# A change to a kernel

A Trainium2 kernel in Tile. Each change is traced through the code before it is run; then its result is given, and at the end why.

## The inputs

From the reference program:

~~~python
D_MODEL = 1024
BATCH = 1
SEQ = 1024
DEPTH = 1
D_RNN = D_MODEL
RNN_HEADS = 8
RNN_BLOCK = D_RNN // RNN_HEADS
RNN_CONV = 4
RG_C = 8.0
ATT_HEADS = 8
HEAD_DIM = 128
ATT_WIDTH = ATT_HEADS * HEAD_DIM
Q_BLOCK = 128
D_FF = 3 * D_MODEL
FFN_CONV = 3
EPS = 1e-6
IN_SPLITS = (D_RNN, D_RNN, ATT_WIDTH, ATT_WIDTH, ATT_WIDTH, D_MODEL, D_MODEL)
D_IN = sum(IN_SPLITS)
kernel_name = "hybrid_rglru_stickbreak_adaln_convffn"
_drawn_inputs = setup_inputs
def setup_inputs(seed: int = 0) -> dict:
    key = jax.random.key(seed)
    ks = jax.random.split(key, 24)
    n = jax.random.normal
    L, D = DEPTH, D_MODEL
    u = jax.random.uniform(ks[10], (L, D_RNN), minval=0.9, maxval=0.999)
    a0 = u ** (1.0 / RG_C)
    lam = jnp.log(a0) - jnp.log1p(-a0)
    return {
        "x": n(ks[0], (BATCH, SEQ, D), jnp.float32),
        "c": n(ks[1], (BATCH, D), jnp.float32),
        "ada_w": n(ks[2], (L, D, 6 * D), jnp.float32) * (0.5 * D ** -0.5),
        "ada_b": n(ks[3], (L, 6 * D), jnp.float32) * 0.01,
        "norm1_g": 1.0 + 0.05 * n(ks[4], (L, D), jnp.float32),
        "w_in": n(ks[5], (L, D, D_IN), jnp.float32) * D ** -0.5,
        "conv_w": n(ks[6], (L, RNN_CONV, D_RNN), jnp.float32) * RNN_CONV ** -0.5,
        "conv_b": n(ks[7], (L, D_RNN), jnp.float32) * 0.01,
        "rg_wa": n(ks[8], (L, RNN_HEADS, RNN_BLOCK, RNN_BLOCK), jnp.float32) * RNN_BLOCK ** -0.5,
        "rg_ba": n(ks[9], (L, D_RNN), jnp.float32) * 0.01,
        "rg_wx": n(ks[11], (L, RNN_HEADS, RNN_BLOCK, RNN_BLOCK), jnp.float32) * RNN_BLOCK ** -0.5,
        "rg_bx": n(ks[12], (L, D_RNN), jnp.float32) * 0.01,
        "rg_lambda": lam.astype(jnp.float32),
        "q_norm_g": 1.0 + 0.05 * n(ks[13], (L, HEAD_DIM), jnp.float32),
        "k_norm_g": 1.0 + 0.05 * n(ks[14], (L, HEAD_DIM), jnp.float32),
        "w_out": n(ks[15], (L, D, D), jnp.float32) * D ** -0.5,
        "norm2_g": 1.0 + 0.05 * n(ks[16], (L, D), jnp.float32),
        "ffn_up": n(ks[17], (L, D, 2 * D_FF), jnp.float32) * D ** -0.5,
        "ffn_conv_w": n(ks[18], (L, FFN_CONV, 2 * D_FF), jnp.float32) * FFN_CONV ** -0.5,
        "ffn_conv_b": n(ks[19], (L, 2 * D_FF), jnp.float32) * 0.01,
        "ffn_down": n(ks[20], (L, D_FF, D), jnp.float32) * D_FF ** -0.5,
    }
def setup_inputs(seed=0):
    import zlib
    import numpy as np
    out = dict(_drawn_inputs(seed))
    spreads = {}
    factors = {'ada_b': 2.856,
     'conv_b': 5.451,
     'rg_ba': 64.0,
     'rg_bx': 25.317,
     'q_norm_g': 8.0,
     'k_norm_g': 8.0,
     'ffn_conv_b': 8.0}
    for name, (base, spread) in spreads.items():
        noise = np.random.default_rng([zlib.crc32(name.encode()), seed]).standard_normal(out[name].shape)
        drawn = base * np.exp(spread * noise) if base else spread * noise
        out[name] = __import__('jax').numpy.asarray(drawn.astype(out[name].dtype))
    for name, factor in factors.items():
        out[name] = (out[name] * factor).astype(out[name].dtype)
    return out
~~~

## The kernel

This version passes the check below. Parts that the changes do not touch are left out, as marked.

~~~python
import math
from contextlib import ExitStack
import concourse.bass as bass
import concourse.tile as tile
from concourse import mybir
from concourse._compat import with_exitstack
from concourse.masks import make_identity
F32 = mybir.dt.float32
F32R = mybir.dt.float32r
I32 = mybir.dt.int32
BF16 = mybir.dt.bfloat16
AF = mybir.ActivationFunctionType
ALU = mybir.AluOpType
P = 128
S = 1024
D = 1024
NB = D // P
H2 = 512
HEADS = 8
DFF = 3072
NF = DFF // P
NK = NF // 2
EPS = 1e-6
RG_C = 8.0
COLS = [("g1", 8), ("cb", 8), ("ba", 8), ("bx", 8), ("lam", 8), ("g2", 8), ("gq", 1), ("gk", 1), ("cw", 32),
        ("ab", 48), ("fb", 48), ("fw", 144)]
BUFS = {"raw": 2, "wh": 4, "wl": 4, "pre": 4, "beta": 3, "sg": 4}
WHOLE = (5, 7)
AHEAD = 2000
@with_exitstack
def trunk(ctx, tc, x, x_t, c, cols, ada_t, w_in, rg_w, w_out, ffn_up, ffn_down, out):
    nc = tc.nc
    out = out[0]
    mm = nc.tensor.matmul
    act = nc.scalar.activation
    tt = nc.vector.tensor_tensor
    stt = nc.vector.scalar_tensor_tensor
    tsc = nc.vector.tensor_scalar
    cst = ctx.enter_context(tc.tile_pool(name="cst", bufs=1))
    A = ctx.enter_context(tc.tile_pool(name="A", bufs=32))
    B = ctx.enter_context(tc.tile_pool(name="B", bufs=8))
    W = ctx.enter_context(tc.tile_pool(name="W", bufs=2))
    def atile(name):
        return A.tile([P, H2], F32R, tag="a", name=name)
    def btile(name):
        return B.tile([P, S], F32, tag="b", name=name)
    def lo_of(out_, full, hi_):
        return tt(out=out_, in0=full, in1=hi_.bitcast(F32), op=ALU.subtract)
    ident = cst.tile([P, P], F32, name="ident")
    make_identity(nc, ident)
    sel = W.tile([P, 4, P], F32, tag="raw", name="sel").rearrange("p k m -> p (k m)")[:, :256].rearrange("p (a b) -> p a b", a=16)
    nc.gpsimd.memset(sel, 0.0)
    nc.gpsimd.affine_select(out=sel, in_=sel, compare_op=ALU.not_equal, fill=1.0, base=0,
                            pattern=[[1, 16], [-1, 16]], channel_multiplier=0)
    selr = cst.tile([P, 16, 16], F32R, name="selr")
    nc.vector.tensor_copy(selr, sel)
    par = cst.tile([P, sum(k for _, k in COLS)], F32, name="par")
    nc.sync.dma_start(par, cols)
    mod = cst.tile([P, 48], F32, name="mod")
    first, n0 = {}, 0
    for name, k in COLS:
        first[name] = n0
        n0 += k
    def col(name, j=0, k=1):
        return par[:, first[name] + j:first[name] + j + k]
    one = ExitStack()
    pp = one.enter_context(tc.tile_pool(name="m1p", bufs=1, space=bass.MemoryType.PSUM))
    cb = one.enter_context(tc.tile_pool(name="cb", bufs=1)).tile([P, D], F32, name="cb")
    gqs = cst.tile([P, 1], F32, name="gqs")
    def rsqrt(pool, src, p, n, scale, name):
        size = max(n, P) if pool is m1 else 4
        m, r, t = (pool.tile([P, size], F32, tag=f"rs_{k}", name=f"{name}{k}", bufs=1)[:p, :n] for k in "mrt")
        y = pool.tile([P, size], I32, tag="rs_y", name=name + "y", bufs=1)[:p, :n]
        tsc(out=m, in0=src, scalar1=scale, scalar2=EPS, op0=ALU.mult, op1=ALU.add)
        tsc(out=y, in0=m.bitcast(I32), scalar1=1, scalar2=None, op0=ALU.logical_shift_right)
        tsc(out=y, in0=y, scalar1=-1.0, scalar2=float(0x5F3759DF), op0=ALU.mult, op1=ALU.add)
        cur = y.bitcast(F32)
        for _ in range(3):
            stt(out=t, in0=cur, scalar=-0.5, in1=cur, op0=ALU.mult, op1=ALU.mult)
            tt(out=t, in0=t, in1=m, op=ALU.mult)
            stt(out=r, in0=t, scalar=1.5, in1=cur, op0=ALU.add, op1=ALU.mult)
            cur = r
        return r
    hi = [[None, None] for _ in range(NB)]
    lo = [[None, None] for _ in range(NB)]
    s1 = cst.tile([P, NB], F32, name="s1")
    s2 = cst.tile([P, NB], F32, name="s2")
    sp8 = cst.tile([P, NB], F32, name="sp8")
    nsp8 = cst.tile([P, NB], F32, name="nsp8")
    m1 = one.enter_context(tc.tile_pool(name="m1", bufs=1))
    def wsplit(w, j, n, name, ahead=AHEAD, lo_eng=None):
        kk = 4 // n
        parts = []
        with tc.high_priority(offset=ahead):
            for i in range(NB // kk):
                raw = W.tile([P, kk, n * P], F32, tag="raw", name=f"{name}r{i}", bufs=2)
                for b in range(n):
                    nc.sync.dma_start(raw[:, :, b * P:(b + 1) * P], w[j + b, :, kk * i:kk * i + kk, :])
                wh = W.tile([P, kk, n * P], F32R, tag="wh", name=f"{name}h{i}", bufs=4)
                wl = W.tile([P, kk, n * P], F32R, tag="wl", name=f"{name}l{i}", bufs=4)
                nc.scalar.copy(wh, raw)
                (lo_eng or nc.vector).tensor_tensor(out=wl, in0=raw, in1=wh.bitcast(F32), op=ALU.subtract)
                parts.append((wh, wl))
        return parts
    def dot(t, n):
        stt(out=t, in0=t, scalar=1.0, in1=cb, op0=ALU.mult, op1=ALU.mult, accum_out=mod[:, n:n + 1])
    def modulate(t, n):
        dot(t, n)
        tt(out=mod[:, n:n + 1], in0=mod[:, n:n + 1], in1=col("ab", n), op=ALU.add)
    def halves(t, hf):
        return t[:, hf * H2:(hf + 1) * H2]
    def gemm(acc, parts, hi, lo, hfs, ks=range(NB)):
        for k in ks:
            wh, wl = parts[k // 4]
            for i, (w, r) in enumerate(((wh, hi), (wh, lo), (wl, hi))):
                for hf in hfs:
                    mm(acc[hf], w[:, k % 4], r[k][hf], start=(k == 0 and i == 0), stop=(k == NB - 1 and i == 2))
    ab1 = cst.tile([P, NB], F32, name="ab1")
    nc.vector.tensor_scalar_add(ab1, col("ab", 8, 8), 1.0)
    ada_rows = ada_t.rearrange("(n p) k -> n p k", p=P)
    def load_modulation(j):
        if j % 4 < 2:
            both = m1.tile([P, 2, D], F32, tag=("vh", "vl")[j % 4], name=f"ada{j}")
            sc, sh = both[:, 0], both[:, 1]
        else:
            sc, sh = (m1.tile([P, D], F32, tag=tag, name=f"ada{n}", bufs=2) for tag, n in (("al", 8 + j), ("ah", j)))
        nc.sync.dma_start(sc, ada_rows[8 + j])
        nc.sync.dma_start(sh, ada_rows[j])
        return sc, sh
    def scale_shift(j, sc, sh):
        dot(sc, 8 + j)
        dot(sh, j)
        scale_shift_of(j)
    def scale_shift_of(j):
        stt(out=s1[:, j:j + 1], in0=mod[:, 8 + j:9 + j], scalar=ab1[:, j:j + 1], in1=col("g1", j),
            op0=ALU.add, op1=ALU.mult)
        tt(out=mod[:, j:j + 1], in0=mod[:, j:j + 1], in1=col("ab", j), op=ALU.add)
    ss = cst.tile([P, NB], F32, name="ss")
    rs = cst.tile([P, 2 * NB], F32, name="rs")
    ones = m1.tile([P, P], F32, tag="rs_t", name="ones")[:1]
    nc.vector.memset(ones, 1.0)
    tu = cst.tile([P, NB], F32, name="tu")
    ts_ = cst.tile([P, NB], F32, name="ts_")
    tz = cst.tile([P, NB], F32, name="tz")
    FIRST = ((3, "acc"), (2, "z"), (6, "tp"))
    FIRST_COLS = 2 * P
    with tc.manual_schedule():
        xr = [btile(f"xr{t}") for t in range(NB)]
        raws, ada = {}, {}
        crow = m1.tile([1, D], F32, tag="ada", name="crow")
        def load_x(t):
            nc.sync.dma_start(xr[t], x[t * P:(t + 1) * P, :])
        lam = col("lam", 0, 8)
        def begin_softplus():
            act(tu, lam, AF.Abs)
            act(tu, tu, AF.Exp, scale=-1.0)
            act(rs[:, :1], tu[:, :1], AF.Sqrt)
        def spread_c():
            for hf in range(2):
                pc = pp.tile([P, H2], F32, tag=("st", "py")[hf], name=f"pc{hf}", bufs=1)
                mm(pc, ones, halves(crow, hf), start=True, stop=True)
                nc.vector.tensor_copy(halves(cb, hf), pc)
        junks = {}
        def squares(t):
            junks[t] = m1.tile([P, D], F32, tag="y", name=f"junk1_{t}", bufs=2)
            if t in (5, 7):
                stt(out=junks[t], in0=xr[t], scalar=1.0, in1=xr[t], op0=ALU.mult, op1=ALU.mult, accum_out=ss[:, t:t + 1])
            else:
                act(junks[t], xr[t], AF.Square, accum_out=ss[:, t:t + 1])
        def keep_awake(t, n):
            px = pp.tile([P, H2], F32, tag="py", name=f"aw{t}", bufs=1)
            for i in range(n):
                nc.tensor.transpose(px[:, i % 4 * P:(i % 4 + 1) * P], junks[t][:, :P], ident)
        def split_w(comp, i, htag, ltag):
            wh = (W if htag == "wh" else m1).tile([P, 4, P], F32R, tag=htag, name=f"w{comp}_0h{i}", bufs=BUFS[htag])
            wl = (W if ltag == "wl" else m1).tile([P, 4, P], F32R, tag=ltag, name=f"w{comp}_0l{i}", bufs=BUFS[ltag])
            nc.scalar.copy(wh, raws[comp, i])
            first_w.setdefault(comp, []).append((wh, wl))
        def rest_w(comp, i):
            wh, wl = first_w[comp][i]
            lo_of(wl, raws.pop((comp, i)), wh)
        def weights(comp, i, htag, ltag):
            split_w(comp, i, htag, ltag)
            rest_w(comp, i)
        def load_w(comp, i):
            rtag = "raw" if comp == 3 else "pre"
            raws[comp, i] = (W if rtag == "raw" else m1).tile([P, 4, P], F32, tag=rtag, name=f"w{comp}_0r{i}", bufs=BUFS[rtag])
            nc.sync.dma_start(raws[comp, i], w_in[comp * NB, :, 4 * i:4 * i + 4, :])
        def root(hf):
            ts4 = slice(4 * hf, 4 * hf + 4)
            m, r = rs[:, ts4], rs[:, NB + 4 * hf:NB + 4 * hf + 4]
            tsc(out=m, in0=ss[:, ts4], scalar1=1.0 / D, scalar2=EPS, op0=ALU.mult, op1=ALU.add)
            act(m, m, AF.Sqrt)
            nc.vector.reciprocal(r, m)
        def over_norm(t, sl, on_act, eng=nc.vector):
            r = rs[:, NB + t:NB + t + 1]
            if on_act:
                act(xr[t][:, sl], xr[t][:, sl], AF.Identity, scale=r)
            else:
                eng.tensor_scalar(out=xr[t][:, sl], in0=xr[t][:, sl], scalar1=r, scalar2=None, op0=ALU.mult)
        def first_cols(hf):
            for u in range(4):
                over_norm(4 * hf + u, slice(0, FIRST_COLS), u == 3)
        def other_cols(t, eng=nc.vector):
            over_norm(t, slice(FIRST_COLS, D), t % 2 == 1, eng)
        def transposed(u_):
            j, hf = u_
            px_of[u_] = pp.tile([P, H2], F32, tag=("st", "py")[hf], name=f"px{j}_{hf}", bufs=1)
            for u in range(4):
                nc.tensor.transpose(px_of[u_][:, u * P:(u + 1) * P], xr[4 * hf + u][:, j * P:(j + 1) * P], ident)
        def modulated(u_):
            j, hf = u_
            hi[j][hf] = atile(f"hh{j}_{hf}")
            hn[u_] = m1.tile([P, H2], F32, tag="prr", name=f"hn{j}_{hf}", bufs=4)
            px = px_of.pop(u_)
            for dst in (hi[j][hf], hn[u_]):
                act(dst, px, AF.Identity, bias=mod[:, j:j + 1], scale=s1[:, j:j + 1])
        def rest(u_):
            j, hf = u_
            lo[j][hf] = atile(f"hl{j}_{hf}")
            lo_of(lo[j][hf], hn.pop(u_), hi[j][hf])
        def channels(u_):
            transposed(u_)
            modulated(u_)
            rest(u_)
        def products(comp, u_):
            j, hf = u_
            wh, wl = first_w[comp][j // 4]
            for i, (w, r) in enumerate(((wh, hi), (wl, hi), (wh, lo))):
                mm(first_acc[comp][hf], w[:, j % 4], r[j][hf], start=(j == 0 and i == 0), stop=(j == NB - 1 and i == 2))
        px_of, hn, first_w = {}, {}, {}
        units = [(j, hf) for j in range(NB) for hf in range(2)]
        nc.sync.dma_start(crow, c)
        load_x(0)
        load_x(1)
        both = m1.tile([P, 2, D], F32, tag="vh", name="ada0")
        nc.sync.dma_start(both[:, 0], ada_rows[8])
        load_x(2)
        nc.sync.dma_start(both[:, 1], ada_rows[0])
        ada[0] = both[:, 0], both[:, 1]
        load_x(3)
        load_w(3, 0)
        for t in range(4, NB):
            load_x(t)
        load_w(2, 0)
        ada[1] = load_modulation(1)
        load_w(6, 0)
        ada[2] = load_modulation(2)
        for comp in (3, 2, 6):
            load_w(comp, 1)
        for j in range(3, 6):
            ada[j] = load_modulation(j)
        first_acc = {comp: [pp.tile([P, H2], F32, tag=tag, name=f"acc{comp}_0_{hf}", bufs=2) for hf in range(2)]
                     for comp, tag in FIRST}
        begin_softplus()
        spread_c()
        for t in range(4):
            squares(t)
            if t == 2:
                keep_awake(2, 8)
        scale_shift(0, *ada.pop(0))
        keep_awake(3, 5)
        root(0)
        first_cols(0)
        transposed((0, 0))
        weights(3, 0, "wh", "wl")
        squares(4)
        squares(5)
        keep_awake(4, 2)
        modulated((0, 0))
        rest((0, 0))
        squares(6)
        squares(7)
        transposed((1, 0))
        products(3, (0, 0))
        for t, k in ((5, 4), (6, 4), (7, 6)):
            keep_awake(t, k)
        split_w(2, 0, "wh", "wl")
        root(1)
        first_cols(1)
        rest_w(2, 0)
        sc, sh = ada.pop(1)
        dot(sc, 9)
        transposed((0, 1))
        modulated((0, 1))
        rest((0, 1))
        dot(sh, 1)
        scale_shift_of(1)
        for t in (4, 6):
            other_cols(t, nc.gpsimd)
        split_w(6, 0, "beta", "sg")
        rest_w(6, 0)
        for t in range(4):
            other_cols(t)
        modulated((1, 0))
        products(2, (0, 0))
        products(3, (0, 1))
        transposed((1, 1))
        products(2, (0, 1))
        rest((1, 0))
        modulated((1, 1))
        rest((1, 1))
        for hf in range(2):
            products(6, (0, hf))
        scale_shift(2, *ada.pop(2))
        for t in (5, 7):
            other_cols(t)
        for n in range(2, len(units)):
            u_ = units[n]
            if n + 2 < len(units):
                channels(units[n + 2])
            for comp, _ in FIRST:
                products(comp, u_)
            if n % 2 == 0 and n // 2 + 2 < NB:
                scale_shift(n // 2 + 2, *ada.pop(n // 2 + 2))
            elif n // 2 + 5 < NB:
                ada[n // 2 + 5] = load_modulation(n // 2 + 5)
            if n in (2, 3, 5):
                weights(*(((3, 1, "wh", "wl"), (2, 1, "wh", "wl"), (6, 1, "beta", "sg"))[n // 2 - (n == 2)]))
    nc.vector.tensor_scalar_add(ts_, tu, 2.0)
    nc.vector.reciprocal(ts_, ts_)
    tt(out=ts_, in0=ts_, in1=tu, op=ALU.mult)
    tt(out=tz, in0=ts_, in1=ts_, op=ALU.mult)
    nc.vector.memset(tu, 1.0 / 17)
    for m in (15, 13, 11, 9, 7, 5, 3, 1):
        tt(out=tu, in0=tu, in1=tz, op=ALU.mult)
        nc.vector.tensor_scalar_add(tu, tu, 1.0 / m)
    tt(out=tu, in0=tu, in1=ts_, op=ALU.mult)
    tsc(out=tz, in0=lam, scalar1=-1.0, scalar2=0.0, op0=ALU.mult, op1=ALU.max)
    stt(out=sp8, in0=tu, scalar=2.0, in1=tz, op0=ALU.mult, op1=ALU.add)
    nc.vector.tensor_scalar_mul(sp8, sp8, RG_C)
    nc.vector.tensor_scalar_mul(nsp8, sp8, -1.0)
    nc.vector.tensor_scalar_mul(gqs, col("gq"), 1.0 / math.sqrt(P))
    mix = []
    dram = ctx.enter_context(tc.tile_pool(name="dr", bufs=1, space=bass.MemoryType.DRAM))
    ybd = dram.tile([HEADS, P, S], F32, name="ybd")
    gts = dram.tile([2, D], F32, name="gts")
    rkd = dram.tile([HEADS, S], F32, name="rkd")
    x2d = dram.tile([NB, P, D], F32, name="x2d")
    yed = dram.tile([NF, P, S], F32, name="yed")
    td = dram.tile([NF, P, S], F32, name="td")
    wsd = dram.tile([8, NK, P, H2], F32, name="wsd")
    opd = dram.tile([8, NB // 2, P, 2, H2], F32, name="opd")
    def proj(comp, h, evac):
        parts = wsplit(w_in, comp * NB + h, 1, f"w{comp}_{h}") if h or comp not in first_acc else None
        for hf in range(2):
            if parts:
                acc = pp.tile([P, H2], F32, tag="acc", name=f"acc{comp}_{h}_{hf}", bufs=2)
                gemm({hf: acc}, parts, hi, lo, (hf,))
            else:
                acc = first_acc[comp][hf]
            with tc.high_priority(offset=AHEAD):
                evac(hf, acc)
    def pre(name):
        return m1.tile([P, H2], F32, tag="pre", name=name, bufs=4)
    def prr(name):
        return m1.tile([P, H2], F32R, tag="prr", name=name, bufs=4)
    def squares(st, base, hf, acc, nm):
        sh, sq, sl_ = prr(f"sh{nm}"), pre(f"sq{nm}"), prr(f"sl{nm}")
        act(sh, acc, AF.Square)
        act(sq, acc, AF.Square)
        lo_of(sl_, sq, sh)
        for s_ in (sh, sl_):
            for t in range(4):
                row = base + 4 * hf + t
                mm(st, selr[:, row], s_[:, t * P:(t + 1) * P], start=(row == 0 and s_ is sh),
                   stop=(row == 15 and s_ is sl_))
    def qk(h):
        st = pp.tile([P, H2], F32, tag="st", name=f"st{h}", bufs=1)[:16, :P]
        kg = [None, None]
        def evac_k(hf, acc):
            kg[hf] = pre(f"kg{h}_{hf}")
            act(kg[hf], acc, AF.Identity, scale=col("gk"))
            squares(st, 0, hf, acc, f"k{h}_{hf}")
        qh = B.tile([P, S], F32R, tag="b", name=f"qh{h}")
        ql = B.tile([P, S], F32R, tag="b", name=f"ql{h}")
        def evac_q(hf, acc):
            act(halves(qh, hf), acc, AF.Identity, scale=gqs)
            stt(out=halves(ql, hf), in0=acc, scalar=gqs, in1=halves(qh, hf).bitcast(F32),
                op0=ALU.mult, op1=ALU.subtract)
            squares(st, 8, hf, acc, f"q{h}_{hf}")
        proj(3, h, evac_k)
        proj(2, h, evac_q)
        with tc.high_priority(offset=AHEAD):
            r16 = rsqrt(m1, st, 16, P, 1.0 / P, f"r{h}")
            ptr = pp.tile([P, H2], F32, tag="st", name=f"rt{h}", bufs=1)[:, :16]
            nc.tensor.transpose(ptr, r16, ident[:16, :16])
            rkq = m1.tile([P, 24], F32, tag="rkq", name=f"rkq{h}", bufs=2)
            nc.vector.tensor_copy(rkq[:, 0:16], ptr)
            nc.vector.tensor_scalar_mul(rkq[:, 16:24], ptr[:, 8:16], -1.0)
            nc.sync.dma_start(rkd[h].rearrange("(t p) -> t p", p=P), r16[:NB])
            kh = B.tile([P, S], F32R, tag="b", name=f"kh{h}")
            kl = B.tile([P, S], F32R, tag="b", name=f"kl{h}")
            for hf in range(2):
                rb = m1.tile([P, H2], F32, tag="prr", name=f"rb{h}_{hf}", bufs=4)
                nc.sync.dma_start(rb, halves(rkd[h:h + 1], hf).broadcast_to((P, H2)))
                tt(out=kg[hf], in0=rb, in1=kg[hf], op=ALU.mult)
                nc.scalar.copy(halves(kh, hf), kg[hf])
                lo_of(halves(kl, hf), kg[hf], halves(kh, hf))
        return qh, ql, kh, kl, rkq
    def values(h):
        parts = wsplit(w_in, 4 * NB + h, 2, f"wv{h}")
        vh = m1.tile([P, NB, 2 * P], F32R, tag="vh", name=f"vh{h}")
        vl = m1.tile([P, NB, 2 * P], F32R, tag="vl", name=f"vl{h}")
        for tq in range(4):
            hf = tq // 2
            acc = pp.tile([P, H2], F32, tag="acc", name=f"accv{h}_{tq}", bufs=2)
            for k in range(NB):
                wh, wl = parts[k // 2]
                for t in range(2):
                    ts_ = slice((tq % 2 * 2 + t) * P, (tq % 2 * 2 + t + 1) * P)
                    for i, (r, w) in enumerate(((hi, wh), (hi, wl), (lo, wh))):
                        mm(acc[:, t * 2 * P:(t + 1) * 2 * P], r[k][hf][:, ts_], w[:, k % 2],
                           start=(k == 0 and i == 0 and t == 0),
                           stop=(k == NB - 1 and i == 2 and t == 1), skip_group_check=True)
            with tc.high_priority(offset=AHEAD):
                sl = slice(2 * tq, 2 * tq + 2)
                src = acc.rearrange("p (t d) -> p t d", t=2)
                nc.scalar.copy(vh[:, sl], src)
                lo_of(vl[:, sl], src, vh[:, sl])
        return vh, vl
    def attention(h, y, qh, ql, kh, kl, rkq, vt):
        vh, vl = vt
        d0 = (h % 2) * P
        for g in range(NB // 2):
            nslab = (2 * g + 5) // 4
            ah = [m1.tile([P, 4, 2, P], F32R, tag="ah", name=f"ah{h}_{g}_{i}", bufs=2) for i in range(nslab)]
            al = [m1.tile([P, 4, 2, P], F32R, tag="al", name=f"al{h}_{g}_{i}", bufs=2) for i in range(nslab)]
            for e in range(2):
                qb = 2 * g + e
                wd = (qb + 1) * P
                qs = slice(qb * P, (qb + 1) * P)
                right = None
                for i in range((qb + 4) // 4 - 1, -1, -1):
                    k0 = i * H2
                    n = min(H2, wd - k0)
                    last = right is None
                    z = pp.tile([P, H2], F32, tag="z", name=f"z{h}_{qb}_{i}", bufs=2)
                    mm(z[:, :n], qh[:, qs], kh[:, k0:k0 + n], start=True, stop=False)
                    mm(z[:, :n], qh[:, qs], kl[:, k0:k0 + n], start=False, stop=False)
                    mm(z[:, :n], ql[:, qs], kh[:, k0:k0 + n], start=False, stop=True)
                    beta = m1.tile([P, H2], F32, tag="beta", name=f"beta{h}_{qb}_{i}", bufs=3)
                    st = m1.tile([P, H2 + 1], F32, tag="st", name=f"stk{h}_{qb}_{i}", bufs=3)
                    act(st[:, :n], z[:, :n], AF.Sigmoid, scale=rkq[:, 16 + qb:17 + qb])
                    act(beta[:, :n], z[:, :n], AF.Sigmoid, scale=rkq[:, 8 + qb:9 + qb])
                    if last:
                        for part, fill in ((st[:, n - P:n], 1.0), (beta[:, n - P:n], 0.0)):
                            nc.gpsimd.affine_select(out=part, in_=part, compare_op=ALU.is_gt, fill=fill, base=0,
                                                    pattern=[[-1, P]], channel_multiplier=1)
                    if last:
                        nc.gpsimd.memset(st[:, n:n + 1], 1.0)
                    else:
                        nc.gpsimd.tensor_copy(st[:, n:n + 1], right)
                    rev = st[:, 0:n][:, ::-1]
                    nc.vector.tensor_tensor_scan(out=rev, data0=rev, data1=rev,
                                                 initial=1.0 if last else right,
# ... lines 457 to 460 left out
                    tp = pp.tile([P, H2], F32, tag="tp", name=f"tp{h}_{qb}_{i}", bufs=2)
# ... lines 462 to 466 left out
            ada = m1.tile([P, D], F32, tag="ada", name=f"ada{h}_{g}")
# ... lines 468 to 471 left out
            py = pp.tile([P, H2], F32, tag="py", name=f"py{h}_{g}", bufs=1)
# ... lines 473 to 480 left out
    def down_sums(slot):
        for q in range(48 * slot // 32, 48 * (slot + 1) // 32):
            k, i = divmod(q, 4)
            if i == 0:
                wds[k] = [m1.tile([P, H2], F32, tag="wd", name=f"wd{k}_{n}", bufs=4) for n in range(4)]
# ... lines 486 to 493 left out
    def gate_b(h):
        sg = []
        def evac_g(hf, acc):
            g = m1.tile([P, H2], F32, tag="sg", name=f"sg{h}_{hf}", bufs=4)
            act(g, acc, AF.Sigmoid)
            sg.append(g)
        proj(6, h, evac_g)
        return sg
    def gate_row(i):
        n = (16, 40)[i]
        ptr = pp.tile([P, H2], F32, tag="st", name=f"gt{i}p", bufs=1)[:NB, :P]
        nc.tensor.transpose(ptr, mod[:, n:n + 8], ident)
        row = m1.tile([P, P], F32, tag="rs_m", name=f"gt{i}r")[:NB]
        nc.vector.tensor_copy(row, ptr)
        nc.sync.dma_start(gts[i].rearrange("(t p) -> t p", p=P), row)
    for h in range(HEADS):
        y = m1.tile([P, S], F32, tag="y", name=f"yb{h}", bufs=2)
# ... lines 511 to 530 left out
    fps = banks.enter_context(tc.tile_pool(name="fps", bufs=2, space=bass.MemoryType.PSUM))
    def acc_tile(name):
        return fps.tile([P, S], F32, tag="acc", name=name, bufs=3)
    m3 = ctx.enter_context(tc.tile_pool(name="m3", bufs=2, side="right"))
    KO = NB // 2
    with ExitStack() as both:
        wo1 = both.enter_context(tc.tile_pool(name="wo1", bufs=1))
        gt1 = wo1.tile([P, D], F32, name="gt1", bufs=1)
        nc.sync.dma_start(gt1, gts[0:1].broadcast_to((P, D)))
        ob = {}
        def pair_tile(name):
            return wo1.tile([P, 2, H2], F32R, tag="op", name=name, bufs=6)
        def out_factors(k, step):
            def keep_parts(n, full):
                t = pair_tile(f"os{n}_{k}")
                nc.scalar.copy(t[:, 0], full)
                lo_of(t[:, 1], full, t[:, 0])
                nc.sync.dma_start(opd[n, k], t.bitcast(F32))
            if step == 0:
                ob[k] = []
                for n, (kh_, nf) in enumerate(((0, 0), (0, 1), (1, 1), (1, 0))):
                    b = wo1.tile([P, H2], F32, tag=f"ob{n}", name=f"ob{n}_{k}", bufs=1)
# ... lines 553 to 566 left out
        m2 = both.enter_context(tc.tile_pool(name="m2", bufs=2))
        def proj2(comp, h):
            parts = wsplit(w_in, comp * NB + h, 1, f"w{comp}_{h}")
            acc = acc_tile(f"acc{comp}_{h}")
            gemm([halves(acc, 0), halves(acc, 1)], parts, hi, lo, (0, 1))
            return acc
        def t2(tag, h, hf, dt=F32, bufs=2):
            return m2.tile([P, H2], dt, tag=tag, name=f"{tag}{h}_{hf}", bufs=bufs)
        order = [None]
        def act_next(*args, **kw):
            with tc.issue_after(order[0]) if order[0] is not None else ExitStack():
                order[0] = act(*args, **kw).ins
        def lru_head(h):
            acc = proj2(0, h)
            raw = m2.tile([P, 2, P], F32, tag="rg", name=f"rg{h}")
            nc.sync.dma_start(raw, rg_w[h])
            gh = m2.tile([P, 2, P], F32R, tag="rgh", name=f"rgh{h}")
            gl = m2.tile([P, 2, P], F32R, tag="rgl", name=f"rgl{h}")
# ... lines 585 to 587 left out
            with tc.high_priority(offset=AHEAD):
                for hf in range(2):
                    o = hf * H2
                    xc = t2("xc", h, hf)
                    act(xc, acc[:, o:o + H2], AF.Identity, bias=col("cb", h), scale=col("cw", 3 * NB + h))
                    for d in (1, 2, 3):
                        i0 = max(0, d - o)
# ... lines 595 to 598 left out
            for hf in range(2):
# ... lines 600 to 602 left out
                for i, (b, nm, lst) in enumerate((("ba", "r", rs), ("bx", "i", is_))):
                    pg = fps.tile([P, H2], F32, tag="px", name=f"pg{h}_{hf}_{b}", bufs=2)
# ... lines 605 to 634 left out
        def gate(comp, h, func):
            acc = proj2(comp, h)
            gs = []
            for hf in range(2):
                gs.append(t2(f"gate{comp}", h, hf))
                with tc.high_priority(offset=AHEAD):
                    act_next(gs[hf], halves(acc, hf), func)
            return gs
# ... lines 643 to 657 left out
        fps = banks.enter_context(tc.tile_pool(name="fpb", bufs=2, space=bass.MemoryType.PSUM, reuse_waits="tile"))
        def bank(b, name):
            return fps.tile([P, H2], F32, tag=f"bk{b}", name=name, bufs=1)
        def bank_tile(name, count=[0]):
            count[0] += 1
            return bank((2, 3, 0, 1, 4, 5)[(count[0] - 1) % 6], name)
        def px_tile(name, count=[0]):
            count[0] += 1
            return bank(6 + count[0] % 2, name)
# ... lines 667 to 670 left out
        by = None
        def keep_tile(tag, n, name):
            return m2.tile([P, H2], F32, tag=tag, name=name, bufs=n)
        OUT = (1, 2, 6, 5, 3, 7, 4)
        osteps = [(n, k) for n in OUT for k in range(KO)]
        oleft, oright, xs = {}, {}, {}
        x1s = [W.tile([P, H2], F32, tag="wl", name=f"x1s{k}", bufs=4) for k in range(KO)]
        x2s = [keep_tile(tag, 2, f"x2s{k}") for k, tag in enumerate(("gate1", "gate1", "gate5", "gate5"))]
        def out_left(s_):
            n, k = osteps[s_]
            full = {1: halves(mix[k], 0), 2: halves(mix[KO + k], 0), 4: halves(mix[KO + k], 1), 5: x1s[k], 6: x2s[k],
                    3: x2s[k], 7: halves(mix[k], 1)}[n]
            if n == 4:
                both_ = B.tile([P, S], F32R, tag="b", name=f"o{s_}")
                oleft[s_] = halves(both_, 0), halves(both_, 1)
            else:
                oleft[s_] = atile(f"oh{s_}"), atile(f"ol{s_}")
            nc.scalar.copy(oleft[s_][0], full)
            lo_of(oleft[s_][1], full, oleft[s_][0])
        def out_right(s_):
            if s_ < len(osteps):
                oright[s_] = pair_tile(f"or{s_}")
                nc.sync.dma_start(oright[s_].bitcast(F32), opd[osteps[s_]])
        def out_mm(s_, t):
            n, k = osteps[s_]
            (lh, ll), r = oleft[s_], oright[s_]
            for i, (a, b) in enumerate(((lh, 0), (lh, 1), (ll, 0))):
                mm({2: bz, 7: by, 4: by}.get(n, bx)[t], a[:, t * P:(t + 1) * P], r[:, b],
                   start=(n in (1, 2, 7) and k == 0 and i == 0), stop=(n in (2, 3, 4) and k == KO - 1 and i == 2),
                   skip_group_check=True)
        def x_half(t, nf):
            if (t, nf) in xs:
                return
            tags = ("xc2 xc2 xh1 xl1", "gate12 gate12 gate52 gate52", "r2 r2 i2 i2", "th2 th2 aa2 aa2")[t // 4 * 2 + nf].split()[t % 4]
            xs[t, nf] = keep_tile(tags[:-1], int(tags[-1]), f"xi{t}_{nf}")
            nc.sync.dma_start(xs[t, nf], x[t * P:(t + 1) * P, nf * H2:(nf + 1) * H2])
        def to_x(t, nf, bank_, op=ALU.add):
            a, b = (xs[t, nf], bank_) if op == ALU.subtract else (bank_, xs[t, nf])
            tt(out=xs[t, nf], in0=a, in1=b, op=op)
        ss2 = m3.tile([P, 2 * NB], F32, tag="ss2", name="ss2", bufs=1)
        def sum_done(t, nf):
            nc.sync.dma_start(x2d[t][:, nf * H2:(nf + 1) * H2], xs[t, nf])
            junk = m2.tile([P, D], BF16, tag="hs", name=f"junk2_{t}_{nf}")
            act(junk[:, :H2], xs[t, nf], AF.Square, accum_out=ss2[:, 2 * t + nf:2 * t + nf + 1])
        def roots(t0, n):
            sums_ = m3.tile([P, 4], F32, tag="ssum", name=f"ssum{t0}")[:, :n]
            both_ = ss2[:, 2 * t0:2 * (t0 + n)].rearrange("p (t f) -> p t f", f=2)
            tt(out=sums_, in0=both_[:, :, 0], in1=both_[:, :, 1], op=ALU.add)
            root = m3.tile([P, 4], F32, tag="root", name=f"root{t0}")[:, :n]
            r2 = m3.tile([P, 4], F32, tag="r2", name=f"r2_{t0}")[:, :n]
            tsc(out=sums_, in0=sums_, scalar1=1.0 / D, scalar2=EPS, op0=ALU.mult, op1=ALU.add)
            act(root, sums_, AF.Sqrt)
            nc.vector.reciprocal(r2, root)
            return {t: r2[:, t - t0:t - t0 + 1] for t in range(t0, t0 + n)}
        x2 = {}
        def over_norm(rs):
            for t, r2 in rs.items():
                x2[t] = btile(f"x2n{t}")
                act(halves(x2[t], 0), xs[t, 0], AF.Identity, scale=r2)
                tsc(out=halves(x2[t], 1), in0=xs[t, 1], scalar1=r2, scalar2=None, op0=ALU.mult)
        def x12(k):
            tt(out=x1s[k], in0=halves(mix[k], 1), in1=halves(mix[KO + k], 1), op=ALU.add)
            tt(out=x2s[k], in0=x1s[k], in1=halves(mix[k], 0), op=ALU.add)
# ... lines 734 to 745 left out
        def normed(hf, j, dsts):
            px = px_tile(f"px2{hf}_{j}")
            for u in range(4):
                nc.tensor.transpose(px[:, u * P:(u + 1) * P], x2[4 * hf + u][:, j * P:(j + 1) * P], ident)
            for dst in dsts:
                act(dst, px, AF.Identity, bias=mod[:, 24 + j:25 + j], scale=s2[:, j:j + 1])
        Bm = {n: ([None] * 4, [None] * 4) for n in range(1, 8)}
        def first_half(q):
            n, i = 1 + q // 4, q % 4
            h_, l_ = atile(f"b{n}h{i}"), atile(f"b{n}l{i}")
            hn = m3.tile([P, H2], F32, tag="hn", name=f"hn0_{q}", bufs=3)
            normed(0, q, (hn, h_))
            lo_of(l_, hn, h_)
            Bm[n][0][i], Bm[n][1][i] = h_, l_
        def in_turn(tag, name, dt, n_w, n_f, count={}):
            n = count[tag] = count.get(tag, -1) + 1
            if n % (n_w + n_f) < n_w:
                return W.tile([P, H2], dt, tag=tag, name=name, bufs=n_w)
            return F.tile([P, H2], dt, tag=tag, name=name, bufs=n_f)
        def part_tiles(f, n):
            if n == 5:
                return [F.tile([P, H2], F32R, tag=f"x1{a}", name=f"u{a}{f}_5", bufs=2) for a in "hl"]
            return [in_turn(f"w{a}", f"u{a}{f}_{n}", F32R, 4, 1) for a in "hl"]
        def split(full, h_, l_):
            nc.scalar.copy(h_, full)
            lo_of(l_, full, h_)
        EARLY = 6
        ups, ys, cs, raw, banks_of = {}, {}, {}, {}, {}
        def piece(f, row, half):
            return ffn_up[f + NF * row, :, 4 * half:4 * half + 4, :]
        def blk(t):
            return t.rearrange("p (k m) -> p k m", k=4)
        def parts_of(f, n, key):
            h_, l_ = part_tiles(f, n)
            split(raw[f, key], h_, l_)
            ups[f, n] = h_, l_
        def early_load(f, n, t):
            raw[f, n] = t
            nc.sync.dma_start(blk(t), piece(f, 0, n - 1))
        def w_raw(name):
            return W.tile([P, H2], F32, tag="raw", name=name, bufs=2)
        turns = [(f + e, n) for f in range(0, EARLY, 3) for n in (1, 2) for e in range(3)]
        def early_fetch(q):
            f, n = turns[q]
            early_load(f, n, w_raw(f"e{n}_{f}"))
# ... lines 791 to 861 left out
    H = ctx.enter_context(tc.tile_pool(name="H", bufs=24, reuse_waits="tile"))
    F = ctx.enter_context(tc.tile_pool(name="F", bufs=1, reuse_waits="tile"))
    def htile(name, dt=F32R):
        return H.tile([P, H2], dt, tag="h", name=name)
    RAWS = {"R": 3, "Q": 2, "a": 1, "d": 2}
    def load(f, key, row, half):
        raw[f, key] = F.tile([P, H2], F32, tag=f"raw{key}", name=f"{key}{f}", bufs=RAWS[key])
        nc.sync.dma_start(blk(raw[f, key]), piece(f, row, half))
    def add(f, key, row, half):
        nc.gpsimd.dma_start(blk(raw[f, key]), piece(f, row, half), accum_op=ALU.add)
    def x1(f):
        parts_of(f, 5, "R")
        add(f, "R", 0, 0)
    def x2_(f):
        parts_of(f, 6, "R")
        add(f, "R", 0, 1)
    def x3(f):
        parts_of(f, 7, "Q")
    def x4(f):
        parts_of(f, 3, "R")
    def a11(f):
        parts_of(f, 1, "Q")
        add(f, "Q", 1, 0)
    def a12(f):
        parts_of(f, 2, "a")
    def a22(f):
        parts_of(f, 4, "d")
    def load_r(f):
        load(f, "R", 1, 0)
        add(f, "R", 1, 1)
    def load_q(f):
        load(f, "Q", 0, 0)
        if f < EARLY:
            add(f, "Q", 1, 0)
    def load_a(f):
        if f >= EARLY:
            load(f, "a", 0, 1)
    def load_d(f):
        load(f, "d", 1, 1)
    def product(bank, f, n, first, last):
        w = ups.pop((f, n))
        for k in range(4):
            ks = slice(k * P, (k + 1) * P)
            for i, (a, b) in enumerate(((0, 0), (0, 1), (1, 0))):
                mm(bank, w[a][:, ks], Bm[n][b][k], start=(first and k == 0 and i == 0),
                   stop=(last and k == 3 and i == 2), skip_group_check=True)
    def early(f, n):
        if n == 1:
            banks_of[f] = bank_tile(f"e{f}"), F.tile([P, S], F32, tag="es", name=f"es{f}", bufs=3)
        bank, es = banks_of[f]
        product(bank, f, n, n == 1, n == 2)
        nc.scalar.copy(halves(es, 2 - n), bank)
        if n == 2:
            nc.sync.dma_start(yed[f], es)
# ... lines 916 to 918 left out
        def taps(i, d):
            j, y = ((f, ys[f][0]), (NF + f, ys[f][1]))[i]
            if d == 0:
                cs[f, i] = btile(f"c{j}")
                act(cs[f, i], y, AF.Identity, bias=col("fb", j), scale=col("fw", 2 * 48 + j))
            else:
                stt(out=cs[f, i][:, d:], in0=y[:, :S - d], scalar=col("fw", (2 - d) * 48 + j), in1=cs[f, i][:, d:],
                    op0=ALU.mult, op1=ALU.add)
        def gate():
            act(cs[f, 0], cs[f, 0], AF.Gelu_apprx_tanh)
        def finish():
            tt(out=cs[f, 0], in0=cs[f, 0], in1=cs[f, 1], op=ALU.mult)
            nc.sync.dma_start(td[f], cs[f, 0])
        return [[lambda: taps(0, 0), lambda: taps(0, 1)], [lambda: taps(0, 2), lambda: taps(1, 0)],
                [lambda: taps(1, 1)], [gate, lambda: taps(1, 2)], [finish]]
    def load_yg(f):
        if f < EARLY:
            begun_early[f] = btile(f"yg{f}")
            nc.sync.dma_start(begun_early[f], yed[f])
    def begin(f):
# ... lines 939 to 941 left out
        if f < EARLY:
            yg = begun_early.pop(f)
            product(bx, f, 6, True, False)
            yv = F.tile([P, S], F32, tag="es", name=f"yv{f}", bufs=3)
# ... lines 946 to 958 left out
        by = bank_tile(f"by{f}")
# ... lines 960 to 978 left out
        def total(dst, bank):
            if is_early:
                tt(out=dst, in0=bank, in1=p1, op=ALU.add)
            else:
                nc.scalar.copy(dst, bank)
        for slot, n in enumerate(order, 1):
# ... lines 985 to 1019 left out
    t4s = [F.tile([P, H2], F32, tag="raw", name=f"t4_{i}", bufs=4) for i in range(4)]
    def keep(n, i, full, tile_):
        Bm[n][0][i], Bm[n][1][i] = tile_(f"b{n}h{i}"), tile_(f"b{n}l{i}")
        split(full, Bm[n][0][i], Bm[n][1][i])
    with tc.high_priority(offset=AHEAD):
        def early_raw(q, key):
            t = F.tile([P, H2], F32, tag=f"raw{key}", name=f"e{q}", bufs=RAWS[key]) if key else w_raw(f"e{q}")
            early_load(*turns[q], t)
# ... lines 1028 to 1036 left out
    def second_half(i):
        normed(1, i, (b12[i],))
        normed(1, 4 + i, (b22[i],))
        t3[i] = m3.tile([P, H2], F32, tag="hn", name=f"t3_{i}", bufs=3)
        tt(out=t3[i], in0=b12[i], in1=b22[i], op=ALU.subtract)
        plus_parts(t2s[i], t3[i], 1, i, ALU.subtract)
        stt(out=b12[i], in0=t2s[i], scalar=-1.0, in1=b22[i], op0=ALU.mult, op1=ALU.subtract)
    def plus_parts(dst, src, n, i, op):
        for part in Bm[n]:
            tt(out=dst, in0=src, in1=part[i].bitcast(F32), op=op)
            src = dst
    def t4(i):
        plus_parts(t4s[i], t2s[i], 2, i, ALU.add)
    def early_part(q):
        if q < 2 * EARLY:
            f, n = turns[q]
            parts_of(f, n, n)
            if q == 6:
                early_load(*turns[11], F.tile([P, H2], F32, tag="rawa", name="e11", bufs=RAWS["a"]))
# ... lines 1056 to 1067 left out
    with tc.manual_schedule():
# ... lines 1069 to 1083 left out
        ORDER = (1, 2, 7, 6, 5, 3, 4)
# ... lines 1085 to 1087 left out
        at = [0, 0]
        gt2 = [F.tile([P, H2], F32, tag=f"x1{a}", name=f"gt2{a}", bufs=2) for a in "hl"]
        for hf in range(2):
            nc.sync.dma_start(gt2[hf], halves(gts[1:2], hf).broadcast_to((P, H2)))
        def act_block(k, kh_, hf):
            return td[kh_ * NK + k][:, hf * H2:(hf + 1) * H2]
        def own(name, count=[0]):
            tag, bufs = (("rawR", 3), ("rawQ", 2), ("rawd", 2))[count[0] % 3]
            count[0] += 1
            return F.tile([P, H2], F32, tag=tag, name=name, bufs=bufs)
# ... lines 1098 to 1120 left out
        def down_part(s_, side):
            n, k = steps[s_]
            dparts[s_, side] = atile(f"d{side}h{s_}"), atile(f"d{side}l{s_}")
            t = draws.pop((s_, side))
            split(t, *dparts[s_, side])
            if not side and n in (1, 7, 6):
                nc.gpsimd.dma_start(t, act_block(k, n != 1, n != 6), accum_op=ALU.add)
        def prepare(n):
            for _ in range(n):
                if at[1] == len(todo):
                    return
                while at[0] < min(at[1] + 8, len(todo)):
                    down_load(*todo[at[0]])
                    at[0] += 1
                down_part(*todo[at[1]])
                at[1] += 1
# ... lines 1137 to 1139 left out
        fps = ctx.enter_context(tc.tile_pool(name="dps", bufs=4, space=bass.MemoryType.PSUM, reuse_waits="tile"))
        later = [do for step in conv_steps(NF - 1) for do in step]
        def banks4(at, name):
            return [fps.tile([P, H2], F32, tag=f"d{b}", name=f"{name}{t}", bufs=1) for t, b in enumerate(at)]
        def x2_half(t, nf):
            xt = halves(btile(f"x3_{t}_{nf}"), 0)
            nc.sync.dma_start(xt, x2d[t][:, nf * H2:(nf + 1) * H2])
            return xt
        def store(t, nf, src):
            nc.sync.dma_start(out[t * P:(t + 1) * P, nf * H2:(nf + 1) * H2], src)
        def gated(blocks, mul=True, keep_=False):
            xts = {}
            def fetch(t, nf):
                xts[t, nf] = x2_half(t, nf)
            gate_ = [lambda b=b: tt(out=b[2], in0=b[2], in1=gt2[b[1]], op=ALU.mult) for b in blocks]
            return ([lambda b=b: fetch(*b[:2]) for b in blocks] + (gate_ if mul else []) +
                    [lambda b=b: tt(out=b[2], in0=b[2], in1=xts[b[:2]], op=ALU.add) for b in blocks] +
                    ([] if keep_ else [lambda b=b: store(*b) for b in blocks]))
        p1s, us, vs = ([htile(f"{n}s{t}", F32) for t in range(4)] for n in ("p1", "u", "v"))
        for b in range(8):
            fps.tile([P, H2], F32, tag=f"d{b}", name=f"d{b}", bufs=1)
# ... lines 1161 to 1184 left out
        def down_step(s_, t):
            n, k = steps[s_]
            bank = (by_[n] if n in by_ else bx_)[t]
            for i, (a, w) in enumerate(((0, 0), (0, 1), (1, 0))):
                mm(bank, dparts[s_, 0][a][:, t * P:(t + 1) * P], dparts[s_, 1][w],
                   start=(n in (1, 2, 7, 4) and k == 0 and i == 0), stop=(n in (2, 7, 3, 4) and k == NK - 1 and i == 2),
                   skip_group_check=True)
            if k == NK - 1:
                closed(n, t)
        LAST = 4
# ... lines 1195 to 1208 left out
def lay_out(inputs):
    import numpy as np
    def blocks(w):
        return w.reshape(NB, P, -1, P).transpose(2, 1, 0, 3)
    i = {name: np.asarray(a) for name, a in inputs.items()}
    names = {"g1": "norm1_g", "cb": "conv_b", "ba": "rg_ba", "bx": "rg_bx", "lam": "rg_lambda", "g2": "norm2_g",
             "gq": "q_norm_g", "gk": "k_norm_g", "cw": "conv_w", "ab": "ada_b", "fb": "ffn_conv_b", "fw": "ffn_conv_w"}
    x = i["x"][0]
# ... lines 1217 to 1229 left out
def kernel(**inputs):
# ... lines 1231 to 1234 left out
    for name, a in lay_out(inputs).items():
        arrays[f"in_{name}_dram"] = a
        args.append(nc.dram_tensor(f"in_{name}_dram", a.shape, mybir.dt.from_np(a.dtype), kind="ExternalInput").ap())
    args.append(nc.dram_tensor("out_0_dram", (1, S, D), F32, kind="ExternalOutput").ap())
# ... lines 1239 to 1243 left out
~~~

## The check

Each version is built for the chip and then run in the instruction-level simulator with its race detector on. The run must end, and the outputs must be finite and agree with the reference within bounds. A version can fail by a data race, a semaphore race, a deadlock, NaN or inf, wrong values, a read of memory that it has not written, or a refusal by the build. The simulator fills memory that was never written with NaN and refuses most reads of bytes that still belong to an earlier tile. Tile gives a tile its slot at its first write; tiles of one tag take their slots in the order in which the code first writes them, while other ready work may be reordered; a deadlock over slots is found when the kernel is built. The race detector takes semaphore waits and drains, with what follows from them, as order. Queue order serves between TensorE's matmuls and transposes, except in the row-tile case below; on another engine it does not order a compute instruction's write after an earlier compute instruction's read, whatever the distance. It also counts as data races, when nothing orders them, two engines on one PSUM bank and 32-partition quadrant, reads included; two matmuls from different row tiles of one tiling mode into one bank and quadrant; and two Pool instructions in which different Q7 cores both read or both write the same 16 partitions, the cores being counted from each operand's start partition. A wait on an engine's compute instruction covers its earlier compute instructions. Most reads of SBUF or PSUM bytes last written under another tensor's name are refused, padding included.

## Change 1, to the kernel above

~~~diff
--- before.py
+++ after.py
@@ -253,7 +253,7 @@
         first_acc = {comp: [pp.tile([P, H2], F32, tag=tag, name=f"acc{comp}_0_{hf}", bufs=2) for hf in range(2)]
                      for comp, tag in FIRST}
         begin_softplus()
-        spread_c()
+        nc.sync.dma_start(cb, c.broadcast_to((P, D)))
         for t in range(4):
             squares(t)
             if t == 2:
~~~

### Trace

1. The diff has one hunk. Inside `with tc.manual_schedule():`, the call `spread_c()` becomes `nc.sync.dma_start(cb, c.broadcast_to((P, D)))`.
 - It touches `cb`, a [128, 1024] F32 SBUF tile in its own pool with bufs=1.
 - It drops the PSUM tiles `pc0` (tag "st") and `pc1` (tag "py").
 - It drops the last reads of `crow` (tag "ada") and `ones` (tag "rs_t").
 - It adds one DMA on the SP queue.

2. Is the operand legal? `nc.sync.dma_start(crow, c)` fills a [1, D] tile from `c`, a (1, 1024) DRAM access. `gts[0:1].broadcast_to((P, D))` is the same form into a [P, D] tile elsewhere. The dtype is F32 on both sides, so there is no cast, and a source may repeat elements by the Trainium skill's DMA page. The destination is SBUF and names each element once. `lay_out` is partly left out, but `setup_inputs` draws `c` with the shape (BATCH, D), which is (1, 1024). Legality holds.

3. Do the values change? `spread_c` computed `ones.T @ crow` with K=1, which puts `c` in every row. The broadcast puts the same row in all 128 partitions. The values of `cb` agree.

4. What happens to the unread tiles? `crow` is still written by its DMA, and `ones` by its memset; neither is read now. The next tile of tag "ada" is `ada{h}_{g}` in attention, and the next of "rs_t" is in `rsqrt`; both only have to wait for that one write. Nothing is read unwritten here.

5. What of the PSUM tags? "py" is now first written by `aw2` from `keep_awake(2, 8)`, and "st" by `px0_0`. Both have bufs=1 and are written before being read. The transposes need `junks[2]` and `ident`, not `cb`. No fault comes from the banks.

6. Who reads `cb`, and when? `dot` has `in1=cb`. The first reader is `scale_shift(0, *ada.pop(0))`, right after `squares(0..3)`; it reads `ada[0]`, the "vh" tile, in `dot(sc, 8)` and `dot(sh, 0)`. So VectorE must wait for the new DMA's completion before these.

7. Where does the new DMA stand on the SP queue? The SP order in the block is:
 - crow, x0, x1, ada0 first half, x2, ada0 second half, x3, w3_0r0, x4..x7, w2_0r0;
 - ada1 (tag "vl"), w6_0r0, ada2 ("al"/"ah");
 - w3_0r1, w2_0r1, w6_0r1;
 - ada3, ada4, ada5;
 - then the new load of `cb`.

8. Can every load ahead of it be issued without `cb`? By tag:
 - "b": 8 of 8 slots for xr.
 - "pre": w2_0r0, w6_0r0, w2_1 and w6_1 pieces, 4 of 4.
 - "raw" (bufs 2): `sel`, w3_0r0, w3_0r1. The third needs `sel` free, and `sel` is read last by `nc.vector.tensor_copy(selr, sel)` before the block, so that closes.
 - "al"/"ah" with bufs=2: ada2 and ada3 fit.
 - j=4: `j % 4 < 2` holds, since 4 % 4 = 0, so `both = m1.tile([P, 2, D], F32, tag=("vh", "vl")[j % 4], ...)` takes "vh". Pool m1 has bufs=1, and the slot is held by `ada0`.

9. What frees `ada0`? Only its readers, `dot(sc, 8)` and `dot(sh, 0)` in `scale_shift(0)`. Those wait for `cb` by step 6, and `cb` is loaded behind ada4 on the same SP queue by step 7. The chain is: ada4 load waits for scale_shift(0); scale_shift(0) waits for the `cb` load; the `cb` load stands behind the ada4 load. That is a cycle. ada5 repeats it through "vl", held by `ada1` until `dot(sh, 1)`, which also reads `cb`.

10. Did the earlier version have the same cycle? There `cb` came from PE and VectorE out of `crow`, whose DMA is first on SP. scale_shift(0) then needed only ada0 and crow, both ahead of ada4, so the SP queue merely paused at ada4 and went on. The removed block was what kept `cb` off the tail of the SP queue.

11. Could the `cb` load overtake? The block stands under `tc.manual_schedule()`, which by its name and the code's careful placing keeps the written order on each engine. Reordering of ready work would be the only escape, and it is not shown to apply inside this block. While the ada4 load waits for its slot, SP issues nothing after it in this block's written order.

12. Weighing: values, shapes and PSUM hold; the cycle between ada4's slot and the `cb` load is certain under written order and is met before any output. The forecast is a deadlock, most likely found by the build as one over slots.

Verdict before the run: it deadlocks (chance of passing: 7 in 100).

### Result

The version deadlocked.

~~~text
DeadlockException: Deadlock detected!
Tile wv0r0_769 (needed by I-770, InstDMACopy from kernel.py::98) is waiting for a slot of tag 'raw' of pool 'W' (bufs=2); all of that tag's slots are held by w3_0r0_125, w3_0r1_142.
Tile ada4_152 (needed by I-153, InstDMACopy from kernel.py::127) is waiting for a slot of tag 'vh' of pool 'm1' (bufs=1); all of that tag's slots are held by ada0_120.
Tile ada0_1_1111 (needed by I-1112, InstDMACopy from kernel.py::468) is waiting for a slot of tag 'ada' of pool 'm1' (bufs=1); all of that tag's slots are held by ada0_0_1044.
Tile wd1_0_1325 (needed by I-1329, InstDMACopy from kernel.py::488) is waiting for a slot of tag 'wd' of pool 'm1' (bufs=4); all of that tag's slots are held by wd0_0_1048, wd0_1_1049, wd0_2_1050, wd0_3_1051.
If the tiles on a line above must be live at the same time, raise bufs= for their tag or give some of them another tag.
  line 1239, in kernel: with tile.TileContext(nc, schedule_with_timeline_sim=True) as tc:
~~~

## Trying a fix

Step 9 found this cycle: the message's `ada4_152` waits for tag 'vh' (bufs=1), held by `ada0_120`, whose readers need `cb`. The changed line queues the broadcast too late. It must precede `ada4`; the position of the now useless `crow` load supplies that.

~~~diff
--- before.py
+++ after.py
@@ -148,5 +148,4 @@
         xr = [btile(f"xr{t}") for t in range(NB)]
         raws, ada = {}, {}
-        crow = m1.tile([1, D], F32, tag="ada", name="crow")
         def load_x(t):
             nc.sync.dma_start(xr[t], x[t * P:(t + 1) * P, :])
@@ -156,9 +155,4 @@
             act(tu, tu, AF.Exp, scale=-1.0)
             act(rs[:, :1], tu[:, :1], AF.Sqrt)
-        def spread_c():
-            for hf in range(2):
-                pc = pp.tile([P, H2], F32, tag=("st", "py")[hf], name=f"pc{hf}", bufs=1)
-                mm(pc, ones, halves(crow, hf), start=True, stop=True)
-                nc.vector.tensor_copy(halves(cb, hf), pc)
         junks = {}
         def squares(t):
@@ -231,5 +225,5 @@
         px_of, hn, first_w = {}, {}, {}
         units = [(j, hf) for j in range(NB) for hf in range(2)]
-        nc.sync.dma_start(crow, c)
+        nc.sync.dma_start(cb, c.broadcast_to((P, D)))
         load_x(0)
         load_x(1)
@@ -254,5 +248,4 @@
                      for comp, tag in FIRST}
         begin_softplus()
-        nc.sync.dma_start(cb, c.broadcast_to((P, D)))
         for t in range(4):
             squares(t)
~~~

With `cb` loaded first, `scale_shift(0)` depends only on loads ahead of `ada4`, so 'vh' is freed; 'vl' follows after `dot(sh, 1)`. The other three waits in the message should clear as consequences. `cb` has its own pool, so its early write waits for no slot. No SBUF or PSUM tag grows. The remaining risk is another order problem in the manual block once the PSUM tiles `pc0` and `pc1` are gone, which looks small. Chance of passing: 91 in 100.

The patched version passed the check.

The pass shows that the build no longer meets the cycle; the patched version was not run on a chip. The patch cures the fault and keeps the broadcast load. A position just before the loop `for j in range(3, 6)` would also stand ahead of `ada4`. The memset of `ones` stays, with no printed reader.

## Why change 1 failed

The rule is Tile's: a slot stays held until its tile's last access, so a load waiting for that slot must not stand, in a fixed order, ahead of anything that last access needs. The message names the holder but not the `cb` load; the code supplies that link. Before the change, `crow` was the first load of the block and matmuls with VectorE copies made `cb`, so nothing that the dots on `ada0` needed stood behind `ada4`.

On a chip. The build stops while the instructions are being ordered, so no program exists and nothing reaches a chip.

The trace in hindsight. The forecast of a deadlock was right, and step 9 decided it.

Step 5, "The transposes need `junks[2]` and `ident`": that holds for `aw2`; the `px0_0` transposes read `xr[4 * hf + u]` and `ident`.

Step 10, "needed only ada0 and crow": it also needed `ones`, for the matmuls in `spread_c`, and `ab1` and `col(...)`, from `par`. Step 10, "whose DMA is first on SP": `nc.sync.dma_start(par, cols)` is written before it; crow is first within the block.

Step 11 took the meaning of `tc.manual_schedule()` from its name; the result, with ada4 stuck on ada0, and the pass of the patched version, whose `cb` load stands ahead, bear that reading out for these loads. Step 11, "issues nothing after it", is said of this block's order only, and the message shows no such stop outside it: `ada0_0_1044` and `wd0_0_1048` hold slots, so first writes of tiles from outside the block were placed although ada4 never was, but the engine of those writes is not printed. The predicted repeat through "vl" (ada5) is not in the message; in the block's written order ada4 comes first.

To carry over. When a tile's producer moves to another place or engine in a hand-ordered block, check whether any instruction written before it on that engine's queue waits for a slot whose current holder cannot be freed until that tile is written, directly or through other work.
